# A change to a kernel

A Trainium2 kernel in raw Bass for eight cores. Each change is traced through the code before it is run; then its result is given, and at the end why.

## The inputs

From the reference program:

~~~python
D_MODEL = 1024
BATCH = 8
SEQ = 4096
DEPTH = 1
DEC_BATCH = 8
DEC_SEQ = 16
PAST_LEN = 4096
CHUNK = 64
D_MIX = D_MODEL
RET_HEADS = 4
RET_DK = 128
RET_DV = 128
RET_WIDTH = RET_HEADS * RET_DV
CONV_WIDTH = D_MIX - RET_WIDTH
CONV_GROUPS = 8
CONV_K = 3
D_FF = 4 * D_MODEL
FFN_CONV_K = 3
ROPE_BASE = 10000.0
EPS = 1e-6
IN_COLS = 3 * RET_HEADS * RET_DK + RET_WIDTH + 3 * CONV_WIDTH
kernel_name = "hybrid_retention_shortconv_streaming_step"
def setup_inputs(seed: int = 0) -> dict:
    key = jax.random.key(seed)
    ks = jax.random.split(key, 20)
    nrm = lambda k, s, sc: jax.random.normal(k, s, jnp.float32) * sc
    gain = lambda k, n: 1.0 + nrm(k, (DEPTH, n), 0.05)
    return {
        "x_prompt": nrm(ks[0], (BATCH, SEQ, D_MODEL), 1.0),
        "x_sample": nrm(ks[1], (DEC_BATCH, DEC_SEQ, D_MODEL), 1.0),
        "state_ret": nrm(ks[2], (DEPTH, DEC_BATCH, RET_HEADS, RET_DK, RET_DV), 0.05),
        "cache_conv": nrm(ks[3], (DEPTH, DEC_BATCH, CONV_K - 1, CONV_WIDTH), 1.0),
        "cache_ffn_conv": nrm(ks[4], (DEPTH, DEC_BATCH, FFN_CONV_K - 1, D_FF), 1.0),
        "w_in": nrm(ks[5], (DEPTH, D_MODEL, IN_COLS), D_MODEL ** -0.5),
        "w_out": nrm(ks[6], (DEPTH, D_MIX, D_MODEL), D_MIX ** -0.5),
        "conv_w": nrm(ks[7], (DEPTH, CONV_K, CONV_WIDTH), CONV_K ** -0.5),
        "ret_norm_w": gain(ks[8], RET_WIDTH),
        "pre_mix_w": gain(ks[9], D_MODEL),
        "post_mix_w": gain(ks[10], D_MODEL),
        "pre_ffn_w": gain(ks[11], D_MODEL),
        "post_ffn_w": gain(ks[12], D_MODEL),
        "w_up": nrm(ks[13], (DEPTH, D_MODEL, D_FF), D_MODEL ** -0.5),
        "w_gate": nrm(ks[14], (DEPTH, D_MODEL, D_FF), D_MODEL ** -0.5),
        "ffn_conv_w": nrm(ks[15], (DEPTH, FFN_CONV_K, D_FF), FFN_CONV_K ** -0.5),
        "w_down": nrm(ks[16], (DEPTH, D_FF, D_MODEL), D_FF ** -0.5),
    }
~~~

## The kernel

This version passes the check below. Parts that the changes do not touch are left out, as marked.

~~~python
import contextlib
import math
import numpy as np
import concourse.bass as bass
import concourse.mybir as mybir
from concourse.bass_utils import run_bass_kernel_spmd
F32 = mybir.dt.float32
BF16 = mybir.dt.bfloat16
I32 = mybir.dt.int32
AF = mybir.ActivationFunctionType
ALU = mybir.AluOpType
D = 1024
SEQ = 4096
DEC = 16
PAST_LEN = 4096
TT = 512
H = 4
DFF = 4096
EPS = 1e-6
NCORES = 8
LG = [math.log(1.0 - 2.0 ** (-5.0 - h)) for h in range(H)]
SC = 128.0 ** -0.5
TWO_PI = 2.0 * math.pi
HB_ACT = (False, False)
HT_ACT = (False, False)
X_POOL = False
C_CAST = 0.12
CAST_ACT = (1, 2, 4, 5, 7)
CAST_LEAD = 6.0
INIT2 = -75.0
INIT3 = -85.0
UG_ACT = (1, 3)
G_FIRST = (2, 0, 1, 3)
G_LATER = (0, 1, 2, 3)
UG_LEAD = 8.0
GROUP_KEYS = ("cst", "so")
C_MM = 0.2165
C_TR = 0.062
C_SEM = 0.12
C_PE_OUT = 0.25
C_DMA_LAT = 2.2
C_DMA_ISSUE = 0.42
BACKLOG = 8.0
DMA_RATE = 300e3
M_SPAN = [0, 0.6] + [0.82] * 6
WB_LEAD = 0.0
def c_act(n, ptr=0, acc=0):
    return 0.19 + 0.00083 * n + 0.093 * ptr + 0.19 * acc
def c_dve(n, fast=1.0):
    return 0.15 + n / (960.0 * fast)
class Prog:
    def __init__(self, nc):
        self.nc = nc
        self.ops = []
        self.last_w = {}
        self.readers = {}
        self.stage = None
        self.prog = {}
    def add(self, eng, fn, reads=(), writes=(), cost=0.1, dma_key=None, nbytes=0, lead=0.0, stage=None, nb=0.0):
        idx = len(self.ops)
        deps = set()
        for r in reads:
            if r in self.last_w:
                deps.add(self.last_w[r])
        for w in writes:
            if w in self.last_w:
                deps.add(self.last_w[w])
            deps.update(self.readers.get(w, ()))
        for r in reads:
            if r[0] in ("pf", "pm", "pT"):
                deps.update(q for q in self.readers.get(r, ()) if self.ops[q]["eng"] != eng)
        for w in writes:
            self.last_w[w] = idx
            self.readers[w] = []
        for r in reads:
            if r not in writes:
                self.readers.setdefault(r, []).append(idx)
        deps.discard(idx)
        if dma_key is not None and dma_key[0] in GROUP_KEYS:
            deps = {d for d in deps if self.ops[d]["dma_key"] != dma_key}
        st = self.stage if stage is None else stage
        at = self.prog.get(st, 0.0)
        if eng == "pe":
            self.prog[st] = at + cost
        fns = fn if isinstance(fn, list) else [fn]
        self.ops.append(dict(eng=eng, fns=fns, deps=deps, dma_key=dma_key, idx=idx, cost=cost, nbytes=nbytes,
                             lead=lead, stage=st, at=at, w=writes, nb=nb))
        return idx
    def handover(self, old, new):
        users = set()
        for k in old:
            if k in self.last_w:
                users.add(self.last_w[k])
            users.update(self.readers.get(k, ()))
        for k in new:
            r = self.readers.setdefault(k, [])
            r.extend(u for u in users if u not in r)
    def order(self, span):
        ops = self.ops
        engs = ["pe", "act", "dve", "pool", "sp"]
        for o in ops:
            b, l = span[o["stage"]]
            o["key"] = b + l * (o["at"] / max(self.prog.get(o["stage"], 1.0), 1e-6)) - o["lead"]
        succ = [[] for _ in ops]
        left = [0] * len(ops)
        for o in ops:
            left[o["idx"]] = len(o["deps"])
            for d in o["deps"]:
                succ[d].append(o["idx"])
        free = {e: 0.0 for e in engs}
        cand = {e: [] for e in engs}
        avail = [o["nb"] for o in ops]
        done = [0.0] * len(ops)
        for o in ops:
            if left[o["idx"]] == 0:
                cand[o["eng"]].append(o["idx"])
        dma_t = 0.0
        seq = {e: [] for e in engs}
        n = 0
        while n < len(ops):
            best = None
            for e in engs:
                c = cand[e]
                if not c:
                    continue
                t = max(free[e], dma_t - BACKLOG) if e == "sp" else free[e]
                pick, pk = None, None
                first, fa = None, None
                for i in c:
                    a = avail[i]
# ... lines 131 to 134 left out
                    elif fa is None or (a, ops[i]["key"], i) < fa:
                        first, fa = i, (a, ops[i]["key"], i)
                if pick is None:
                    pick, st = first, fa[0]
                else:
                    st = t
# ... lines 141 to 154 left out
            for s in succ[i]:
                left[s] -= 1
                q = ops[s]
                extra = 0.0 if q["eng"] == e == "pe" else C_SEM
                base = free[e] if q["eng"] == e == "pe" else done[i] + extra
                avail[s] = max(avail[s], base)
                if left[s] == 0:
                    cand[q["eng"]].append(s)
            n += 1
        self.seq = seq
        return max(done)
    def emit(self):
# ... lines 167 to 169 left out
        for o in ops:
            for d in o["deps"]:
                p = ops[d]
                if p["eng"] == "pe" and o["eng"] == "pe":
                    continue
                needed.add(d)
        eng_names = ["pe", "act", "dve", "pool", "sp"]
        dma_counts = {}
        dma_keys = []
        for e in eng_names:
            count = 0
            for o in self.seq[e]:
# ... lines 182 to 188 left out
                elif o["idx"] in needed:
                    count += 1
                    o["tok"] = (("eng", e), count)
                else:
                    o["tok"] = None
# ... lines 194 to 196 left out
        with contextlib.ExitStack() as es:
            sems = {}
            for e in eng_names:
                sems[("eng", e)] = es.enter_context(nc.semaphore("s_" + e))
            for i, k in enumerate(dma_keys):
                sems[("dma", k)] = es.enter_context(nc.semaphore("d%d" % i))
            block = es.enter_context(nc.Block())
            final_waits = [(("dma", k), dma_counts[k]) for k in dma_keys]
            def run(engname, eng, is_last=False):
                waited = {}
                for o in self.seq[engname]:
                    need = {}
                    for d in o["deps"]:
                        p = ops[d]
                        if p["eng"] == "pe" and engname == "pe":
                            continue
                        sk, val = p["tok"]
# ... lines 214 to 216 left out
                    for sk, val in todo[:-1]:
                        eng.wait_ge(sems[sk], val)
                        waited[sk] = val
                    inst = None
                    for j, f in enumerate(o["fns"]):
                        inst = f(eng)
                        if j == 0 and todo:
                            sk, val = todo[-1]
# ... lines 225 to 228 left out
                        inst.then_inc(sems[sk], 16 if sk[0] == "dma" else 1)
                if is_last:
                    for sk, val in final_waits:
                        eng.wait_ge(sems[sk], val)
            @block.tensor
            def _(e):
                run("pe", e)
            @block.scalar
            def _(e):
                run("act", e)
            @block.vector
            def _(e):
                run("dve", e)
            @block.gpsimd
            def _(e):
                run("pool", e)
            @block.sync
            def _(e):
                run("sp", e, is_last=True)
def build_program():
    nc = bass.Bass("TRN2", target_bir_lowering=False, dynamic_dma_scratch_size=1024)
    P = Prog(nc)
    def din(name, shape):
        return nc.dram_tensor(name, shape, F32, kind="ExternalInput").ap()
    def dout(name, shape):
        return nc.dram_tensor(name, shape, F32, kind="ExternalOutput").ap()
# ... lines 255 to 265 left out
    slab_s = nc.dram_tensor("slab_s", [9, 128, 8, 512], BF16).ap()
    wug_s = nc.dram_tensor("wug_s", [32, 128, 2, 8, 128], BF16).ap()
    wdn_s = nc.dram_tensor("wdn_s", [4, 128, 8, 1024], BF16).ap()
    fs_s = nc.dram_tensor("fs_s", [8, DEC, 128], F32).ap()
    rot_s = nc.dram_tensor("rot_s", [128, 33, 2, 64], F32).ap()
    def sb(name, shape, dt):
        return nc.alloc_sbuf_tensor(name, shape, dt).ap()
    NX = 9
    NSTG = 3
    NACT = 12
    NWUG = 4
    x_sb = sb("x_sb", [128, NX, D], F32)
    hT2 = sb("hT2", [128, 2, 8, TT], BF16)
    hT_s = sb("hT_s", [128, 8, DEC], BF16)
# ... lines 280 to 331 left out
    def ps(name, shape, dt):
        return nc.alloc_psum_tensor(name, shape, dt).ap()
# ... lines 334 to 338 left out
    pT = ps("pT", [128, 1024], BF16)
    def dma(out, in_, reads, writes, key, nbytes, lead=0.0, stage=None, eng="sp", nb=0.0):
        P.add(eng, lambda e: e.dma_start(out=out, in_=in_), reads, writes, cost=C_DMA_ISSUE, dma_key=key,
              nbytes=nbytes, lead=lead, stage=stage, nb=nb)
    def op(eng, f, reads, writes, cost, lead=0.0, stage=None):
        P.add(eng, f, reads, writes, cost=cost, lead=lead, stage=stage)
    ctr = {"sm": 0, "sf": 0, "pm": 0, "pf": 0, "rot": 0, "sbf": 0, "retb": 0, "hb": 0, "stg": 0, "slab": 0, "act": 0, "hc": 0, "yc": 0, "op": 0, "fb": 0, "wug": 0}
    def nxt(name, n):
        k = ctr[name] % n
        ctr[name] += 1
        return k
    wide = [False]
    def pm_bank():
        if wide[0]:
            k = nxt("pm", 7)
            return (pM[k], ("pm", k)) if k < 3 else (pF[k - 3], ("pf", k - 3))
        k = nxt("pm", 3)
        return pM[k], ("pm", k)
    def pf_bank():
        if wide[0]:
            k = nxt("pf", 6)
            return (pF[k], ("pf", k)) if k < 4 else (pM[k - 4], ("pm", k - 4))
        k = nxt("pf", 4)
        return pF[k], ("pf", k)
    P.stage = "init"
    T1 = ptmp[:, 3072:3200]
    T2 = ptmp[:, 3200:3328]
    dma(T2[0:8, :], cc_in.rearrange("r (j p) -> (r j) p", p=128), [], [("T2", 0)], ("cst",), 4096, eng="act")
    dma(T2[8:72, :], cf_in.rearrange("r (c p) -> (r c) p", p=128), [], [("T2", 1)], ("cst",), 32768, eng="act")
    dma(T2[72:80, :], pre_mix.rearrange("o (k p) -> (o k) p", p=128), [], [("T2", 2)], ("cst",), 4096, eng="act")
    dma(T2[80:88, :], pre_ffn.rearrange("o (k p) -> (o k) p", p=128), [], [("T2", 3)], ("cst",), 4096, eng="act")
    dma(T2[88:92, :], ret_w.rearrange("o (k p) -> (o k) p", p=128), [], [("T2", 4)], ("cst",), 4096, eng="act")
    dma(T1[0:96, :], ffn_cw.rearrange("i (c p) -> (i c) p", p=128), [], [("T1", 0)], ("cst",), 49152, eng="act")
    dma(T1[96:108, :], conv_w.rearrange("i (j p) -> (i j) p", p=128), [], [("T1", 1)], ("cst",), 6144, eng="act")
    op("dve", lambda e: e.memset(negh, -0.5), [], [("negh",)], 0.1)
    idi = ptmp[:, 0:128].bitcast(I32)
# ... lines 375 to 391 left out
    def fwc(c, i):
        return cvec[:, i * 32 + c:i * 32 + c + 1]
    def cwc(j, i):
        return cvec[:, 96 + i * 4 + j:97 + i * 4 + j]
    def pmw(k):
        return cvec[:, 180 + k:181 + k]
    def pfw(k):
        return cvec[:, 188 + k:189 + k]
    def rtw(h):
        return cvec[:, 196 + h:197 + h]
# ... lines 402 to 441 left out
    MASK = [("mask2", h) for h in range(H)]
    MASKS = [("mask2s", h) for h in range(H)]
# ... lines 444 to 448 left out
    def rot_table(n0, nb, scr, ot, O_, PK, pi=None):
# ... lines 450 to 453 left out
        A_, Q_, K_, R_ = PK
# ... lines 455 to 473 left out
    for t in range(9):
        if t == 0:
            tl = dict(t=0, nt=DEC, ns=1, msz=[DEC], tab0=0, xsrc=[xs], ydst=[ys], hf=halo_s, hfk="halo_s", st=1, slots=[8],
                      hT=hT_s, hk=[("hT_s",)], set=setS, nset=setS, facc=facc_s, fk="faccs")
        else:
            base = (t - 1) * TT
            q = (t - 1) % 2
            tl = dict(t=t, nt=TT, ns=4, msz=[128] * 4, tab0=1 + (t - 1) * 4, xsrc=[xp[base + s * 128: base + (s + 1) * 128, :] for s in range(4)],
                      ydst=[yp[base + s * 128: base + (s + 1) * 128, :] for s in range(4)], hf=halo_f, hfk="halo_f", st=0,
                      slots=[4 * q + s for s in range(4)], hT=hT2[:, q], hk=[("hT", q, s) for s in range(4)],
                      set=setB if t == 2 else set0 if t == 1 else setA, nset=setB if t == 1 else setA,
                      facc=facc_0 if t == 1 else f_acc, fk="facc0" if t == 1 else "facc")
# ... lines 486 to 489 left out
    RTMP = [("tmpA", b, i) for b in range(2) for i in range(3)]
    def flat32(ap):
        return ap.rearrange("p s c -> p (s c)").bitcast(F32)
    STG = [(stg[:, k], [("stg", k)]) for k in range(NSTG)]
    STG_M = STG + [(wug[:, q].rearrange("p u k j -> p (u k j)").bitcast(F32), [("wug", q, u, kc) for u in range(2) for kc in range(8)]) for q in range(2, NWUG)]
    STG_F = STG + [(flat32(a), [("stgx", k)]) for k, a in enumerate((kte, v_sb, gs))]
    ring = [STG_M]
    def stage_f32(src, nbytes, lead):
        k = nxt("stg", len(ring[0]))
        ap, res = ring[0][k]
        dma(ap if len(src.shape) == 2 else ap.rearrange("p (a b) -> p a b", a=src.shape[1]), src, [], res, ("stg", res[0]), nbytes, lead=lead)
        return ap, res
# ... lines 502 to 506 left out
    castn = [0]
    def cast(dst, src, rk, wk, n, scale=None, eng=None, lead=0.0):
        castn[0] += 1
        if eng == "act":
            if scale is None:
                op("act", lambda e: e.activation(out=dst, in_=src, func=AF.Copy), rk, wk, c_act(n), lead)
            else:
                op("act", lambda e: e.activation(out=dst, in_=src, func=AF.Copy, scale=scale), rk, wk, c_act(n, 1), lead)
        else:
            if scale is None:
                op("dve", lambda e: e.tensor_copy(out=dst, in_=src), rk, wk, C_CAST + 0.00094 * n, lead)
            else:
                op("dve", lambda e: e.tensor_scalar(out=dst, in0=src, scalar1=scale, scalar2=None, op0=ALU.mult), rk, wk, C_CAST + 0.00094 * n, lead)
    SLABS = [(slab[:, q], [("slab", q, k) for k in range(8)]) for q in range(2)]
    slab_x = wug[:, 0:2].rearrange("p a u k j -> p (a u k j)").rearrange("p (k c) -> p k c", c=512)
    SLABX = [[("wug", k // 4, (k % 4) // 2, 4 * (k % 2) + q) for q in range(4)] for k in range(8)]
    def load_slab(first, g):
        sl = nxt("slab", 3 if first else 2)
        dst, kk_ = (slab_x, SLABX) if sl == 2 else (SLABS[sl][0], [[k] for k in SLABS[sl][1]])
        if first:
            for kp in range(4):
                src = w_in_v[g][:, 2 * kp:2 * kp + 2, :] if g < 7 else w_out_v[g - 7][:, 2 * kp:2 * kp + 2, :]
                if g == 8:
                    ring[0] = STG
                sa, sr = stage_f32(src, 524288, 30.0 if g == G_FIRST[0] else 12.0)
                for kk in range(2):
                    kc = 2 * kp + kk
                    if g < 7:
                        sc, rk = pmw(kc), [("cv2",)]
                    elif kc < 4:
                        sc, rk = rtw(kc), [("cvr",)]
                    else:
                        sc, rk = None, []
                    cast(dst[:, kc, :], sa[:, kk * 512:(kk + 1) * 512], sr + rk, kk_[kc], 512, sc,
                         "act" if kc in CAST_ACT else "dve", CAST_LEAD)
            dma(slab_s[g], dst, [k for q in kk_ for k in q], [("slab_s", g)], ("wbs", sl), 1048576, lead=-15.0)
        else:
            dma(dst, slab_s[g], [("slab_s", g)], [k for q in kk_ for k in q], ("slab", sl), 1048576, lead=20.0)
        return dst, [k for q in kk_ for k in q]
    def norm(tl, s, second=False):
        m = tl["msz"][s]
        c = 12 * nxt("sm", 8)
        ssa = stat_m[:m, c:c + 1]; aa = stat_m[:m, c + 1:c + 2]; ra = stat_m[:m, c + 2:c + 3]
        RS = ("stm", c)
        hbi = nxt("hb", 2)
        xs_ = tl["slots"][s]
        op("act", lambda e: e.activation(out=hb[:m, hbi, :], in_=x_sb[:m, xs_, :], func=AF.Square, accum_out=ssa), [("x", xs_), RS], [RS, ("hb", hbi)], c_act(1024, 0, 1))
        op("dve", lambda e: e.tensor_scalar(out=aa, in0=ssa, scalar1=1.0 / D, scalar2=EPS, op0=ALU.mult, op1=ALU.add), [RS], [RS], 0.16)
        op("pool", lambda e: e.tensor_tensor(out=ra, in0=aa, in1=negh[:m, 0:1], op=ALU.pow), [RS, ("negh",)], [RS], 0.8)
        if wide[0] and HB_ACT[second]:
            op("act", lambda e: e.activation(out=hb[:m, hbi, :], in_=x_sb[:m, xs_, :], func=AF.Copy, scale=ra), [("x", xs_), RS], [("hb", hbi)], c_act(1024, 1))
        else:
            op("dve", lambda e: e.tensor_scalar(out=hb[:m, hbi, :], in0=x_sb[:m, xs_, :], scalar1=ra, scalar2=None, op0=ALU.mult),
               [("x", xs_), RS], [("hb", hbi)], 0.78)
        op("pe", [lambda e, k=k: e.transpose(out=pT[:, k * 128: k * 128 + m], in_=hb[:m, hbi, k * 128:(k + 1) * 128], identity=ident[:m, :m]) for k in range(8)],
           [("hb", hbi), ("ident",)], [("pT",)], 8 * C_TR)
        src = pT.rearrange("p (k c) -> p k c", c=128)[:, :, :m]
        dst = tl["hT"][:, :, s * 128:s * 128 + m]
        if wide[0] and HT_ACT[second]:
            op("act", lambda e: e.activation(out=dst, in_=src, func=AF.Copy), [("pT",)], [tl["hk"][s]], c_act(1024))
        else:
            op("dve", lambda e: e.tensor_copy(out=dst, in_=src), [("pT",)], [tl["hk"][s]], 0.7)
    def post(src_ap, src_res, out_ap, out_res, st_tile, sk, nm, s, m, wb_tile, wb_key, sq_out, sq_res, xs_, part=None):
        c = 12 * nxt(sk, nm) if sk == "sm" else 6 * nxt(sk, nm)
        ssa = st_tile[:m, c:c + 1]; aa = st_tile[:m, c + 1:c + 2]; ra = st_tile[:m, c + 2:c + 3]
        RS = ("st" + sk[1], c)
        gw = lambda hs: op("dve", lambda e: e.tensor_tensor(out=out_ap[:, hs], in0=src_ap[:, hs], in1=wb_tile[:m, hs], op=ALU.mult),
                           src_of(hs) + [wb_key], out_of(hs), 0.15 + 0.00106 * (hs.stop - hs.start))
        gx = lambda hs: op("dve", lambda e: e.scalar_tensor_tensor(out=x_sb[:m, xs_, hs], in0=out_ap[:, hs], scalar=ra, in1=x_sb[:m, xs_, hs], op0=ALU.mult, op1=ALU.add),
                           out_of(hs) + [RS, ("x", xs_)], [("x", xs_)] if part is None else [("xh", hs.start // 512)], 0.15 + 0.0011 * (hs.stop - hs.start))
        src_of = lambda hs: src_res if hs.stop - hs.start == D else [src_res[hs.start // 512]]
        out_of = lambda hs: out_res if hs.stop - hs.start == D else [out_res[hs.start // 512]]
        sq = lambda hs, ss: op("act", lambda e: e.activation(out=sq_out[:m, hs], in_=src_ap[:, hs], func=AF.Square, accum_out=ss), src_of(hs) + [RS], [RS] + sq_res, c_act(hs.stop - hs.start, 0, 1))
        whole, halves = slice(0, D), (slice(0, 512), slice(512, D))
        if part is None:
            sq(whole, ssa)
            op("dve", lambda e: e.tensor_scalar(out=aa, in0=ssa, scalar1=1.0 / D, scalar2=EPS, op0=ALU.mult, op1=ALU.add), [RS], [RS], 0.16)
            op("pool", lambda e: e.tensor_tensor(out=ra, in0=aa, in1=negh[:m, 0:1], op=ALU.pow), [RS, ("negh",)], [RS], 0.8)
            gw(whole)
            gx(whole)
        else:
            sa2 = st_tile[:m, c + 3:c + 4]; a2 = st_tile[:m, c + 4:c + 5]
            sq(halves[0], ssa)
            op("dve", lambda e: e.tensor_scalar(out=aa, in0=ssa, scalar1=1.0 / D, scalar2=EPS, op0=ALU.mult, op1=ALU.add), [RS], [RS], 0.16)
            gw(halves[0])
            sq(halves[1], sa2)
            op("dve", lambda e: e.scalar_tensor_tensor(out=a2, in0=sa2, scalar=1.0 / D, in1=aa, op0=ALU.mult, op1=ALU.add), [RS], [RS], 0.16)
            op("pool", lambda e: e.tensor_tensor(out=ra, in0=a2, in1=negh[:m, 0:1], op=ALU.pow), [RS, ("negh",)], [RS], 0.8)
            gw(halves[1])
            for q, hs in enumerate(halves):
                gx(hs)
                part(q, hs)
    def tr_to(src_of, rsrc, dst, wk, m):
        op("pe", [lambda e, h=h: e.transpose(out=pT[:, h * 128: h * 128 + m], in_=src_of(h), identity=ident[:m, :m]) for h in range(H)],
           rsrc + [("ident",)], [("pT",)], 4 * C_TR)
        src = pT[:, 0:512].rearrange("p (k c) -> p k c", c=128)[:, :, :m]
        op("act", lambda e: e.activation(out=dst, in_=src, func=AF.Copy), [("pT",)], [wk], c_act(512))
    def mixer(tls, stage_i):
        first = stage_i == 0
        P.stage = ("M", stage_i)
        for tl in tls:
            for s in range(tl["ns"]):
                m = tl["msz"][s]
                dma(x_sb[:m, tl["slots"][s], :], tl["xsrc"][s], [], [("x", tl["slots"][s])], ("x", tl["slots"][s]), m * 4096,
                    lead=25.0 - s if not first else 0.0 if tl["t"] == 0 else 4.0 - s if tl["t"] == 2 else (130.0, 31.0, 29.0, 28.0)[s])
            if not first:
                tab0, ns = tl["tab0"], tl["ns"]
                dma(cs[:, 0:ns], rot_s[:, tab0:tab0 + ns], [("rot_s", n) for n in range(tab0, tab0 + ns)], [("cs", "A")], ("cs",), ns * 65536, lead=20.0)
        for n_, g in enumerate(G_FIRST if first else G_LATER):
            sl = load_slab(first, g)
            for tl in tls:
                if n_ == 0:
                    for s in range(tl["ns"]):
                        norm(tl, s)
                for s in range(tl["ns"]):
                    tok_group(tl, g, sl, s)
        sl_hc = load_slab(first, 6)
        sl_c = load_slab(first, 5)
        for tl in tls:
            if tl["t"] == 0:
                op("dve", lambda e: e.tensor_copy(out=S_bfs, in_=S2[:, 1]), [("S", 1, h) for h in range(H)], [("S_bfs",)], 0.35)
            for s in range(4):
                if s < tl["ns"]:
                    ret_a(tl, s)
                conv_in(tl, s, sl_hc, sl_c)
                if s < tl["ns"]:
                    ret_b_part(tl, s)
            if tl["t"] == 0:
                dma(srs.rearrange("h d e -> d h e"), S2[:, 1], [("S", 1, h) for h in range(H)], [], ("so", "s0"), 262144)
            if tl["t"] == 8:
                dma(srp.rearrange("h d e -> d h e"), S2[:, 0], [("S", 0, h) for h in range(H)], [], ("so", "p0"), 262144)
        sl_b = load_slab(first, 4)
        for tl in tls:
            for j in range(4):
                conv_out(tl, j, sl_b)
        so = [load_slab(first, 7), load_slab(first, 8)]
        for tl in tls:
            for s in range(tl["ns"]):
                out_proj(tl, s, so)
                norm(tl, s, True)
    def tok_group(tl, g, sl, s):
        B, p, hT, hk, m = tl["set"], tl["set"]["p"], tl["hT"], tl["hk"], tl["msz"][s]
        tix = 0 if tl["t"] == 0 else 1
        cols = slice(s * 128, s * 128 + m)
        pq, RB = pm_bank()
        op("pe", [lambda e, k=k: e.matmul(pq[:m, :], lhsT=hT[:, k, cols], rhs=sl[0][:, k, :], start=(k == 0), stop=(k == 7)) for k in range(8)],
           [hk[s]] + sl[1], [RB], 8 * C_MM)
        if g in (0, 1):
            rb = nxt("rot", 2)
            cst, CK = B["cs"], B["csk"]
            pqv = pq[:m, :].rearrange("p (h two d) -> p h two d", h=H, two=2)
            cb = cst[:m, s, 0, :].unsqueeze(1).unsqueeze(1).broadcast_to([m, H, 2, 64])
            sbb = cst[:m, s, 1, :].unsqueeze(1).broadcast_to([m, H, 64])
            t1 = tmpA_b[:m, rb * 1024:rb * 1024 + 512].rearrange("p (h two d) -> p h two d", h=H, two=2)
            t2 = tmpA_b[:m, rb * 1024 + 512:(rb + 1) * 1024].rearrange("p (h two d) -> p h two d", h=H, two=2)
            RT0, RT1, RT2 = ("tmpA", rb, 0), ("tmpA", rb, 1), ("tmpA", rb, 2)
            op("dve", lambda e: e.tensor_tensor(out=t1, in0=pqv, in1=cb, op=ALU.mult), [RB, CK], [RT0], 0.69)
            op("dve", lambda e: e.tensor_tensor(out=t2[:, :, 0, :], in0=pqv[:, :, 1, :], in1=sbb, op=ALU.mult), [RB, CK], [RT1], 0.42)
            op("dve", lambda e: e.tensor_tensor(out=t2[:, :, 1, :], in0=pqv[:, :, 0, :], in1=sbb, op=ALU.mult), [RB, CK], [RT2], 0.42)
            qr = qrot[:m, rb, :].rearrange("p (h two d) -> p h two d", h=H, two=2)
            RQ0, RQ1 = ("qrot", rb, 0), ("qrot", rb, 1)
            op("pool", lambda e: e.tensor_tensor(out=qr[:, :, 0, :], in0=t1[:, :, 0, :], in1=t2[:, :, 0, :], op=ALU.subtract), [RT0, RT1], [RQ0], 0.7)
            op("pool", lambda e: e.tensor_tensor(out=qr[:, :, 1, :], in0=t1[:, :, 1, :], in1=t2[:, :, 1, :], op=ALU.add), [RT0, RT2], [RQ1], 0.75)
            if g == 1:
                teb = te_t[:m, tix, :].unsqueeze(2).broadcast_to([m, H, 128])
                kd = B["kte"]
                kdst = kd[:m, s, :].rearrange("p (h d) -> p h d", h=H)
                qsrc = qrot[:m, rb, :].rearrange("p (h d) -> p h d", h=H)
                op("pool", lambda e: e.tensor_tensor(out=kdst, in0=qsrc, in1=teb, op=ALU.mult), [RQ0, RQ1, ("te_t",)], [("kte", p, s)], 1.05)
                tr_to(lambda h: kd[:m, s, h * 128:(h + 1) * 128], [("kte", p, s)], B["kT"][:, :, cols], ("kT", p, s), m)
            else:
                tr_to(lambda h: qrot[:m, rb, h * 128:(h + 1) * 128], [RQ0, RQ1], B["qT"][:, :, cols], ("qT", p, s), m)
        elif g == 2:
            op("act", lambda e: e.activation(out=B["v_sb"][:m, s, :], in_=pq[:m, :], func=AF.Copy), [RB], [("v_sb", p, s)], c_act(512))
        else:
            hi = nxt("hc", 2)
            op("act", lambda e: e.activation(out=hc_sb[:m, hi, :], in_=pq[:m, :], func=AF.Tanh, scale=0.5), [RB], [("hc_sb", hi)], c_act(512))
            op("dve", lambda e: e.scalar_tensor_tensor(out=B["gs"][:m, s, :], in0=hc_sb[:m, hi, :], scalar=1.0, in1=pq[:m, :],
                                                       op0=ALU.add, op1=ALU.mult), [RB, ("hc_sb", hi)], [("gs", p, s)], 0.72)
    def feat(tl, sl, j):
        nt = tl["nt"]
        hT = tl["hT"]
        pq, RB = pm_bank()
        op("pe", [lambda e, k=k: e.matmul(pq[:, :nt], lhsT=sl[0][:, k, j * 128:(j + 1) * 128], rhs=hT[:, k, :nt], start=(k == 0), stop=(k == 7)) for k in range(8)],
           tl["hk"][:tl["ns"]] + sl[1], [RB], 8 * C_MM * nt / 512 + 0.02)
        return pq, RB
    def ret_a(tl, s):
        B, p, m, t, st = tl["set"], tl["set"]["p"], tl["msz"][s], tl["t"], tl["st"]
        qT_, kT_, kte_, v_ = B["qT"], B["kT"], B["kte"], B["v_sb"]
        cols = slice(s * 128, s * 128 + m)
        sc_, RSC = pm_bank()
        kv_, RKV = pm_bank()
        op("pe", [lambda e, h=h: e.matmul(sc_[:m, h * 128:h * 128 + m], lhsT=kT_[:, h, cols], rhs=qT_[:, h, cols], start=True, stop=True) for h in range(H)],
           [("kT", p, s), ("qT", p, s)], [RSC], 4 * C_TR)
# ... lines 701 to 712 left out
    def ret_b_part(tl, s):
# ... lines 714 to 726 left out
        RS = ("stm", c)
# ... lines 728 to 743 left out
    def conv_in(tl, j, sl_hc, sl_c):
        nt, p, zb = tl["nt"], tl["set"]["p"], tl["set"]["z"]
        pq, RB = feat(tl, sl_hc, j)
        hi = nxt("hc", 2)
        op("act", lambda e: e.activation(out=hc_sb[:, hi, :nt], in_=pq[:, :nt], func=AF.Copy), [RB], [("hc_sb", hi)], c_act(nt))
        pq2, RB2 = feat(tl, sl_c, j)
        op("dve", lambda e: e.tensor_tensor(out=zb[:, j, 2:2 + nt], in0=pq2[:, :nt], in1=hc_sb[:, hi, :nt], op=ALU.mult),
           [RB2, ("hc_sb", hi)], [("z", p, j)], c_dve(nt))
    def mixc(tl, j):
        nt = tl["nt"]
        return tl["set"]["z"][:, j, 2:2 + nt // 2].bitcast(BF16)
    def conv_out(tl, j, sl_b):
# ... lines 756 to 763 left out
        ZK, ZH = ("z", p, j), ("zh", p, j)
# ... lines 765 to 773 left out
    def out_proj(tl, s, so):
# ... lines 775 to 786 left out
        sq_ = hc_sb[:, q % 2, :].bitcast(BF16)
        post(pw[:m, :], RW, tp_[:m, :], RP, stat_m, "sm", 8, s, m, wb_post_mix, ("wb_post_mix",), sq_, [("hc_sb", q % 2)], tl["slots"][s])
    def load_ug(first, c):
        sl = (c + 2) % NWUG if first else nxt("wug", NWUG)
        if first:
            if c % 2 == 0:
                for u, wv in ((0, w_up_v), (1, w_gate_v)):
# ... lines 794 to 803 left out
        return sl
    def load_dn(first, g, cc):
        if first:
            sa, sr = stage_f32(w_dn_v[g * 8 + cc], 524288, 25.0)
            cast(wdn[:, cc, :], sa, sr, [("wdn", cc)], 1024, None, "act")
            if cc == 7:
                dma(wdn_s[g], wdn, [("wdn", q) for q in range(8)], [("wdn_s", g)], ("wbd",), 2097152, lead=-12.0)
        elif cc == 0:
            dma(wdn, wdn_s[g], [("wdn_s", g)], [("wdn", q) for q in range(8)], ("wdn",), 2097152, lead=25.0)
# ... lines 813 to 815 left out
    def chunk(tl, c, sl):
# ... lines 817 to 824 left out
        PU, RU = pf_bank()
        PG, RG = pf_bank()
# ... lines 827 to 833 left out
        op("act", lambda e: e.activation(out=accv[:, :nt], in_=PU[:, :nt], func=AF.Identity, scale=fwc(c, 2)), [RU, ("cv1",)], [RACC], c_act(nt, 1))
        op("dve", lambda e: e.scalar_tensor_tensor(out=accv[:, :nt], in0=upv[:, 1:1 + nt], scalar=fwc(c, 1), in1=accv[:, :nt],
                                                   op0=ALU.mult, op1=ALU.add), [RUP, RACC, ("cv1",)], [RACC], c_dve(nt) + 0.09)
        op("dve", lambda e: e.scalar_tensor_tensor(out=accv[:, :nt], in0=upv[:, 0:nt], scalar=fwc(c, 0), in1=accv[:, :nt],
                                                   op0=ALU.mult, op1=ALU.add), [RUP, RACC, ("cv1",)], [RACC], c_dve(nt) + 0.09)
        op("act", lambda e: e.activation(out=glv[:, :nt], in_=accv[:, :nt], func=AF.Gelu_apprx_tanh), [RACC], [RGL], c_act(nt))
        op("dve", lambda e: e.tensor_tensor(out=ad[:, :nt], in0=PG[:, :nt], in1=glv[:, :nt], op=ALU.mult), [RG, RGL], [AK], c_dve(nt))
    qf = qrot.rearrange("p a c -> p (a c)").bitcast(F32)
    upS = qf[:, 0:144].rearrange("p (c t) -> p c t", c=8)
    accS = qf[:, 144:272].rearrange("p (c t) -> p c t", c=8)
    tS = qf[:, 272:400].rearrange("p (c t) -> p c t", c=8)
    glS = qf[:, 400:464].bitcast(BF16).rearrange("p (c t) -> p c t", c=8)
    def chunk_s(tl, c, sl):
        g, cc = divmod(c, 8)
        bank, RK = pM[2], ("pm", 2)
        fns = [lambda e, k=k, u=u: e.matmul(bank[:, u * 128 + cc * 16:u * 128 + cc * 16 + 16], lhsT=wug[:, sl, u, k, :], rhs=hT_s[:, k, :],
                                            start=(k == 0), stop=(k == 7)) for u in range(2) for k in range(8)]
        op("pe", fns, tl["hk"] + [("wug", sl, u, k) for u in range(2) for k in range(8)], [RK], 0.46)
        tl["aslot"][c] = (act_s[:, c, :], ("act_s", c))
        if cc < 7:
            return
        hs = halo_s[:, 8 * g:8 * g + 8, :]
        HK = [(tl["hfk"], q) for q in range(8 * g, 8 * g + 8)]
        wv = [cvec[:, i * 32 + 8 * g:i * 32 + 8 * g + 8].unsqueeze(2).broadcast_to([128, 8, DEC]) for i in range(3)]
        up_b = bank[:, 0:128].rearrange("p (c t) -> p c t", c=8)
        ga_b = bank[:, 128:256].rearrange("p (c t) -> p c t", c=8)
        U, A_, T_, G_ = [("fs", q) for q in range(4)]
        op("pool", lambda e: e.tensor_copy(out=upS[:, :, 0:2], in_=hs), HK, [U], 0.25)
        op("act", lambda e: e.activation(out=upS[:, :, 2:18], in_=up_b, func=AF.Copy), [RK, U], [U], 0.3)
        op("pool", lambda e: e.tensor_copy(out=hs, in_=upS[:, :, 16:18]), [U] + HK, HK, 0.25)
        op("dve", lambda e: e.tensor_tensor(out=accS, in0=upS[:, :, 2:18], in1=wv[2], op=ALU.mult), [U, ("cv1",)], [A_], 0.29)
        for i in (1, 0):
            op("dve", lambda e, i=i: e.tensor_tensor(out=tS, in0=upS[:, :, i:i + 16], in1=wv[i], op=ALU.mult), [U, ("cv1",)], [T_], 0.29)
            op("dve", lambda e: e.tensor_tensor(out=accS, in0=accS, in1=tS, op=ALU.add), [T_, A_], [A_], 0.29)
        op("act", lambda e: e.activation(out=glS, in_=accS, func=AF.Gelu_apprx_tanh), [A_], [G_], 0.3)
        op("dve", lambda e: e.tensor_tensor(out=act_s[:, 8 * g:8 * g + 8, :], in0=ga_b, in1=glS, op=ALU.mult), [RK, G_], [("act_s", q) for q in range(8 * g, 8 * g + 8)], 0.29)
    faF = Pm.rearrange("p h c -> p (h c)").bitcast(F32)[:, 128:256]
    def down_s(tl, cs_, g):
        al = [tl["aslot"][c] for c in cs_]
        start, last = tl["done"] == 0, tl["done"] + len(cs_) == 32
        tl["done"] += len(cs_)
        pd, RD = pf_bank()
        n = len(cs_)
        op("pe", [lambda e, q=q, j=j: e.matmul(pd[:, j * DEC:(j + 1) * DEC], lhsT=wdn[:, cs_[q] % 8, j * 128:(j + 1) * 128], rhs=al[q][0],
                                               start=(q == 0), stop=(q == n - 1)) for j in range(8) for q in range(n)],
           [a[1] for a in al] + [("wdn", c % 8) for c in cs_], [RD], 8 * n * 0.029)
        if start:
            op("act", lambda e: e.activation(out=faF, in_=pd[:, 0:128], func=AF.Copy), [RD], [("faF",)], c_act(128))
        else:
            op("dve", lambda e: e.tensor_tensor(out=faF, in0=faF, in1=pd[:, 0:128], op=ALU.add), [RD, ("faF",)], [("faF",)], 0.29)
        if last:
            pt, RT = pf_bank()
            tT = qf[:, 144:272]
            op("pe", lambda e: e.transpose(out=pt[:, 0:128], in_=faF, identity=ident_f), [("faF",), ("ident_f",)], [RT], 0.4)
            op("act", lambda e: e.activation(out=tT, in_=pt[:, 0:128], func=AF.Copy), [RT], [("fs", 1)], c_act(128))
            dma(fs_s.rearrange("j t d -> (j t) d"), tT, [("fs", 1)], [("fs_s",)], ("fst",), 65536, lead=10.0)
            RF = [("faccs", 0, 0), ("faccs", 0, 1)]
            fa = facc_s[:DEC, 0, :]
            dma(fa.rearrange("t (j d) -> t j d", j=8), fs_s.rearrange("j t d -> t j d"), [("fs_s",)], RF, ("fst2",), 65536, lead=10.0)
            post(fa, RF, fa, RF, stat_f, "sf", 4, 0, DEC, wb_post_ffn, ("wb_post_ffn",), junk, [("junk",)], 8)
            dma(ys, x_sb[:DEC, 8, :], [("x", 8)], [], ("y", 8), DEC * 4096)
    def down(tl, cs_, g):
        if tl["t"] == 0:
            return down_s(tl, cs_, g)
        fa, fk, al = tl["facc"], tl["fk"], [tl["aslot"][c] for c in cs_]
        start, last = tl["done"] == 0, tl["done"] + len(cs_) == 32
        tl["done"] += len(cs_)
        act_free.extend(a[1][1] for a in al if a[1][1] < act_n[0])
        n = len(cs_)
        for s in range(tl["ns"]):
            m = tl["msz"][s]
            cols = slice(s * 128, s * 128 + m)
            for half in range(2):
                pd, RD = pf_bank()
                hs = slice(half * 512, (half + 1) * 512)
                op("pe", [lambda e, q=q, hs=hs, m=m, cols=cols, pd=pd: e.matmul(pd[:m, :], lhsT=al[q][0][:, cols], rhs=wdn[:, cs_[q] % 8, hs],
                                                                                start=(q == 0), stop=(q == n - 1)) for q in range(n)],
                   [a[1] for a in al] + [("wdn", c % 8) for c in cs_], [RD], n * C_MM)
                if start:
                    op("act", lambda e, s=s, m=m, hs=hs, pd=pd: e.activation(out=fa[:m, s, hs], in_=pd[:m, :], func=AF.Copy), [RD], [(fk, s, half)], c_act(512))
                else:
                    op("dve", lambda e, s=s, m=m, hs=hs, pd=pd: e.tensor_tensor(out=fa[:m, s, hs], in0=fa[:m, s, hs], in1=pd[:m, :], op=ALU.add),
                       [RD, (fk, s, half)], [(fk, s, half)], 0.69)
            if last:
                RF = [(fk, s, 0), (fk, s, 1)]
                end = tl["t"] == 8 and s == 3
                part = lambda q, hs: dma(tl["ydst"][s][:, hs], x_sb[:m, tl["slots"][s], hs], [("xh", q)], [], ("y", 9 + q), m * 2048)
                post(fa[:m, s, :], RF, fa[:m, s, :], RF, stat_f, "sf", 4, s, m, wb_post_ffn, ("wb_post_ffn",), junk, [("junk",)], tl["slots"][s], part if end else None)
                if end:
                    continue
                dma(tl["ydst"][s], x_sb[:m, tl["slots"][s], :], [("x", tl["slots"][s])], [], ("y", tl["slots"][s]), m * 4096)
    def ffn(parts, stage_i):
        P.stage = ("F", stage_i)
        first = stage_i == 0
        used = sorted(set(c for _, cl in parts for c in cl))
        loaded = -1
        for k, c in enumerate(used):
            g = c // 8
            on = [tl for tl, cl in parts if c in cl]
            sl = load_ug(first, c)
            for tl in on:
                if tl["t"] == 0:
                    chunk_s(tl, c, sl)
                else:
                    chunk(tl, c, sl)
            if k == 0 or used[k - 1] // 8 != g:
                for tl, cl, g_ in pending:
                    down(tl, cl, g_)
                pending.clear()
            if first:
                load_dn(True, g, c % 8)
            elif loaded != g and (k > 0 and used[k - 1] // 8 == g):
                load_dn(False, g, 0)
                loaded = g
            if k == len(used) - 1 or used[k + 1] // 8 != g:
                pending.extend((tl, [q for q in cl if q // 8 == g], g) for tl, cl in parts if any(q // 8 == g for q in cl))
    def cache_out(cc_o, cf_o, zb, zk, hf, hfk, tag, rows):
        R5 = ("pm", 2)
        t_ = hc_sb.rearrange("p a c -> p (a c)")[:, rows * 512:(rows + 1) * 512]
        fns = []
        for r in range(2):
            fns.append(lambda e, r=r: e.transpose(out=pM[2][:32, r * 128:(r + 1) * 128], in_=hf[:, :, r], identity=ident_f))
            fns.append(lambda e, r=r: e.transpose(out=pM[2][:4, (2 + r) * 128:(3 + r) * 128], in_=zb[:, :, r], identity=ident_f))
        op("pe", fns, [(hfk, c) for c in range(32)] + [("zh", zk, j) for j in range(4)] + [("ident_f",)], [R5], 1.0)
        op("act", lambda e: e.activation(out=t_[:32, 0:512], in_=pM[2][:32, :], func=AF.Copy), [R5], [("hc_sb", rows)], 0.65)
        for r in range(2):
            dma(cf_o[r].rearrange("(c p) -> c p", p=128), t_[:32, r * 128:(r + 1) * 128], [("hc_sb", rows)], [], ("so", tag), 16384)
            dma(cc_o[r].rearrange("(j p) -> j p", p=128), t_[:4, (2 + r) * 128:(3 + r) * 128], [("hc_sb", rows)], [], ("so", tag), 2048)
    def keys(name, p, n=4):
        return [(name, p, q) for q in range(n)]
    slab_keys = [("slab", q, k) for q in range(2) for k in range(8)]
    wdn_keys = [("wdn", q) for q in range(8)]
    facc0_keys = [("facc0", q, h) for q in range(4) for h in range(2)]
    wide[0] = True
    mixer([tiles[1], tiles[2], tiles[0]], 0)
    P.handover(keys("qT", "B") + keys("kT", "B") + keys("kte", "B") + keys("v_sb", "B"), wdn_keys)
    P.handover(keys("gs", "B") + keys("z", "B") + keys("zh", "B"), [("act", q) for q in range(NACT)])
    P.handover([("rot_first",)], [("acc", 0), ("acc", 1)])
    P.handover([("pt", q) for q in range(14)] + [("T1", 0), ("T1", 1)] + [("T2", q) for q in range(5)],
               [("facc", q, h) for q in range(4) for h in range(2)])
    P.handover(keys("qT", "A"), [("act", NACT + q) for q in range(4)])
    P.handover(keys("kT", "A"), [("act", NACT + 4 + q) for q in range(4)])
    for q, name in enumerate(("kte", "v_sb", "gs")):
        P.handover(keys(name, "A"), [("stgx", q)])
    P.handover(slab_keys, facc0_keys)
    P.handover(RTMP, [("faccs", 0, h) for h in range(2)])
    P.handover([("kte", "S", 0), ("gs", "S", 0), ("S_bfs",)], [("facc", q, h) for q in range(4) for h in range(2)])
    P.handover([("v_sb", "S", 0), ("cs", "S"), ("qT", "S", 0), ("kT", "S", 0)], [("junk",)])
    P.handover([("ret_b", 0, h) for h in range(H)], [("act_s", c) for c in range(32)])
    P.handover([("yc", 0), ("yc", 1), ("hc_sb", 0), ("hc_sb", 1)], [("rt", q) for q in range(4)])
    P.handover([("hb", 0), ("hb", 1)], [("rto",)])
    P.handover([("qrot", q, h) for q in range(2) for h in range(2)], [("fs", q) for q in range(4)])
    P.handover([("Pm",)], [("pos_fp",), ("inv_f",), ("faF",)])
    P.stage = "rot"
    posinv = Pm.rearrange("p h c -> p (h c)").bitcast(F32)
    op("dve", lambda e: e.tensor_copy(out=posinv[:, 0:33], in_=pos_fp0), [("pos_fp0",)], [("pos_fp",)], 0.2)
    op("dve", lambda e: e.tensor_copy(out=posinv[:, 33:97], in_=inv_f0), [("inv_f0",)], [("inv_f",)], 0.2)
    P.handover([("pos_fp0",), ("inv_f0",)], [("facc", q, h) for q in range(4) for h in range(2)])
    for n0 in (9, 17, 25):
        hbf = hb.rearrange("p a c -> p (a c)").bitcast(F32).rearrange("p (n two i) -> p n two i", n=8, two=2)
        rot_table(n0, 8, [yc[:, 0], yc[:, 1], hc_sb[:, 0], hc_sb[:, 1]], hbf, ("rto",), [("rt", q) for q in range(4)], posinv)
        dma(rot_s[:, n0:n0 + 8], hbf, [("rto",)], [("rot_s", n) for n in range(n0, n0 + 8)], ("rot", 0), 524288)
    ring[0] = STG_F
    ffn([(tiles[1], range(32)), (tiles[2], range(0, 32, 2)), (tiles[0], range(32))], 0)
    wide[0] = False
    act_n[0] = NACT
    act_free[:] = [k for k in act_free if k < NACT]
    ffn([(tiles[2], range(1, 32, 2))], 1)
    P.handover([("act", NACT + q) for q in range(4)], keys("qT", "A"))
    P.handover([("act", NACT + 4 + q) for q in range(4)], keys("kT", "A"))
    for q, name in enumerate(("kte", "v_sb", "gs")):
        P.handover([("stgx", q)], keys(name, "A"))
    P.handover(facc0_keys, slab_keys)
    P.handover([("faccs", 0, h) for h in range(2)], RTMP)
    P.handover([("act_s", c) for c in range(32)], [("ret_b", 0, h) for h in range(H)])
    P.handover([("rt", q) for q in range(4)], [("yc", 0), ("yc", 1), ("hc_sb", 0), ("hc_sb", 1)])
    P.handover([("rto",)], [("hb", 0), ("hb", 1)])
    P.handover([("fs", q) for q in range(4)], [("qrot", q, h) for q in range(2) for h in range(2)])
    P.handover([("pos_fp",), ("inv_f",), ("faF",)], [("Pm",)])
    for t in range(3, 9):
        mixer([tiles[t]], t - 2)
        ffn([(tiles[t], range(32))], t - 1)
    P.stage = ("F", 7)
    for tl, cl, g_ in pending:
# ... lines 1018 to 1035 left out
_CACHE = {}
# ... lines 1037 to 1063 left out
~~~

## The check

Each version is built for the chip and then run in the instruction-level simulator with its race detector on. The run must end, and the outputs must be finite and agree with the reference within bounds. A version can fail by a data race, a semaphore race, a deadlock, NaN or inf, wrong values, a read of memory that it has not written, or a refusal by the build. The simulator fills memory that was never written with NaN and refuses most reads of bytes that still belong to an earlier tile. The race detector takes semaphore waits and drains, with what follows from them, as order. Queue order serves between TensorE's matmuls and transposes, except in the row-tile case below; on another engine it does not order a compute instruction's write after an earlier compute instruction's read, whatever the distance. It also counts as data races, when nothing orders them, two engines on one PSUM bank and 32-partition quadrant, reads included; two matmuls from different row tiles of one tiling mode into one bank and quadrant; and two Pool instructions in which different Q7 cores both read or both write the same 16 partitions, the cores being counted from each operand's start partition. A wait on an engine's compute instruction covers its earlier compute instructions. Most reads of SBUF or PSUM bytes last written under another tensor's name are refused, padding included.

## Change 1, to the kernel above

~~~diff
--- before.py
+++ after.py
@@ -33,6 +33,7 @@
 G_FIRST = (2, 0, 1, 3)
 G_LATER = (0, 1, 2, 3)
 UG_LEAD = 8.0
+XY_Q = "act"
 GROUP_KEYS = ("cst", "so")
 C_MM = 0.2165
 C_TR = 0.062
@@ -607,7 +608,7 @@
         for tl in tls:
             for s in range(tl["ns"]):
                 m = tl["msz"][s]
-                dma(x_sb[:m, tl["slots"][s], :], tl["xsrc"][s], [], [("x", tl["slots"][s])], ("x", tl["slots"][s]), m * 4096,
+                dma(x_sb[:m, tl["slots"][s], :], tl["xsrc"][s], [], [("x", tl["slots"][s])], ("x" if first else "xq", tl["slots"][s]), m * 4096, eng="sp" if first else XY_Q,
                     lead=25.0 - s if not first else 0.0 if tl["t"] == 0 else 4.0 - s if tl["t"] == 2 else (130.0, 31.0, 29.0, 28.0)[s])
             if not first:
                 tab0, ns = tl["tab0"], tl["ns"]
@@ -921,7 +922,7 @@
                 post(fa[:m, s, :], RF, fa[:m, s, :], RF, stat_f, "sf", 4, s, m, wb_post_ffn, ("wb_post_ffn",), junk, [("junk",)], tl["slots"][s], part if end else None)
                 if end:
                     continue
-                dma(tl["ydst"][s], x_sb[:m, tl["slots"][s], :], [("x", tl["slots"][s])], [], ("y", tl["slots"][s]), m * 4096)
+                dma(tl["ydst"][s], x_sb[:m, tl["slots"][s], :], [("x", tl["slots"][s])], [], ("y", tl["slots"][s]), m * 4096, eng=XY_Q)
     def ffn(parts, stage_i):
         P.stage = ("F", stage_i)
         first = stage_i == 0
~~~

### Trace

1. The diff by hunk.
   - Hunk 1 adds the constant `XY_Q = "act"`.
   - Hunk 2, in `mixer`: x loads of later stages (`first` false, tiles 3 to 8) move from the sp queue to the act queue, and their semaphore key changes from `("x", slot)` to `("xq", slot)`. Slots 0 to 7 of `x_sb` are touched. First-stage loads keep sp and `("x", slot)`.
   - Hunk 3, in `down`: the y stores from `x_sb` of tiles 1 to 8 move to act with key `("y", slot)`; tile 8's s = 3 leaves earlier through `continue`.

2. Do the arguments parse and reach `P.add`? `dma(out, in_, reads, writes, key, nbytes, lead=0.0, stage=None, eng="sp", nb=0.0)` has `eng`. In hunk 2 `eng=` precedes `lead=`, both keywords, which is legal. The constant dmas already use `eng="act"`, with the same `e.dma_start(out=, in_=)`. The Trainium skill names ACT as a HWDGE issuer, and these are plain fp32 copies, so no cast arises.

3. Does any semaphore key get increments from two queues? `("x", s)`: only first-stage loads, on sp, slots 0 to 8. `("xq", s)`: only later loads, on act. `("y", s)` for s = 0 to 7: only `down`, on act. `("y", 8)`: the sample store in `down_s`, on sp. `("y", 9)` and `("y", 10)`: the `part` stores, on sp. Every key stays on one queue. This matters because `emit` counts dma values per engine in `self.seq[e]`; a key split over two queues would get values that no order guarantees, and the key renaming in hunk 2 prevents that.

4. Can two DMAs of one key be in flight? Slot 0 holds tiles 1, 3, 5, 7, since `q = (t - 1) % 2`. The tile 5 load writes `("x", 0)`, so its deps are the last writer (the `gx` of tile 3) and the readers since, among them tile 3's y store. That store depends on `gx`, which follows tile 3's load through norm and post. So `xq,0` goes 16, 32, 48 with each load waiting on the chain behind the earlier one. For `y,0`, tile 3's store follows tile 3's load, which waits on tile 1's store as a reader. The values 16, 32, 48, 64 are likewise ordered. The three trips close alike.

5. Does the first later load wait for the first-stage data? Tile 3, slot 0: `last_w[("x", 0)]` is tile 1's `gx` on dve, and tile 1's y store is among the readers. Both become deps whatever the queues. A DMA's token is its dma semaphore, so the wait is for completion, not issue.

6. On act, a dependency on an earlier act DMA: is the wait skipped for the same engine? The printed skip in `run` is `if p["eng"] == "pe" and engname == "pe"`, only for pe. So a load on act waits for its store's dma semaphore. Some lines of the `todo` building are left out; the printed part gives `sk, val = p["tok"]`.

7. Act compute tokens: does a DMA on act disturb the `("eng", "act")` count? A DMA has its own branch before `elif o["idx"] in needed`; those lines are left out, but the act constant loads already mix with act compute.

8. Can act block for ever? `order` emits an op only once its predecessors have been emitted (`left[s] == 0`), so all queues follow one topological sequence. A DMA waiting at the head of act waits only for ops earlier in that sequence; no cycle can form. The blocking `t` for sp's BACKLOG differs for act, which affects only time.

9. Tile 8, s = 3: `part` writes are on sp, with `gx` writing `("xh", h)` rather than `("x", 7)`. Does anything later load slot 7? No tile follows, so these keys meet no reuse. Its `gx` reads `("x", 7)`, whose last writer follows the xq load. The load itself is ordered by step 5.

10. Number of semaphores: dma keys gain `("xq", 0..7)`, eight more. Of 256 per core, five are engine semaphores. Printed keys: cst 1, x 9, y 11, so 3, stg at most 8, wbs 3, slab 2, and a handful besides; load_ug's share is hidden but indexed by a few slots. A total near 60 to 80 leaves room.

11. `final_waits` on sp covers every key in `dma_keys`, gathered over all engines, so act stores are waited for at the end. Changed order of `seq` also moves other ops, yet ring and bank choices are fixed at trace time by `nxt`, with deps recorded then, so reordering keeps every dependency.

12. DRAM side: `xsrc` is input only, and `ydst` rows are distinct per tile and s, so moving queues creates no overlap.

13. Nothing found fails. The riskiest access is the later load over a slot still being stored on the same act queue; `deps.update(self.readers.get(w, ()))` with the pe-only skip closes it, and the `"xq"` key closes the shared count. The forecast is a pass, with some doubt left for hidden lines of `emit` and `run`.

Verdict before the run: it passes the check (chance of passing: 91 in 100).

### Result

The version passed the check. It also gave the right result on a Trainium2 chip.

## Why change 1 passed

A near version deadlocked:

~~~text
DeadlockException: Deadlock detected!
simulate(): machine quiescent with 65 timeline(s) still parked — deadlock:
  core 0 I-11260: parked on SemWait { wait: SyncWait { sync_type: semaphore, id: 108, ant_name: Some("d3"), wait_mode: sem_ge_imm, wait_value: Some(64), wait_reg: None }, receive_overhead_ns: 8 }
  core 0 I-13416: parked on SemWait { wait: SyncWait { sync_type: semaphore, id: 101, ant_name: Some("s_act"), wait_mode: sem_ge_imm, wait_value: Some(5), wait_reg: None }, receive_overhead_ns: 7 }
[cut]
~~~

From that version to this one:

~~~diff
--- before.py
+++ after.py
@@ -609,5 +609,5 @@
             for s in range(tl["ns"]):
                 m = tl["msz"][s]
-                dma(x_sb[:m, tl["slots"][s], :], tl["xsrc"][s], [], [("x", tl["slots"][s])], ("x", tl["slots"][s]), m * 4096, eng="sp" if first else XY_Q,
+                dma(x_sb[:m, tl["slots"][s], :], tl["xsrc"][s], [], [("x", tl["slots"][s])], ("x" if first else "xq", tl["slots"][s]), m * 4096, eng="sp" if first else XY_Q,
                     lead=25.0 - s if not first else 0.0 if tl["t"] == 0 else 4.0 - s if tl["t"] == 2 else (130.0, 31.0, 29.0, 28.0)[s])
             if not first:
~~~

The risk lies in the semaphore count of the x loads. Each DMA gets a target value on its key, and `emit` assigns these in `for e in eng_names`, with `dma_counts = {}` made once above that loop. Since `act` precedes `sp` in the list, one key shared by both queues numbers the act loads first.

In the near version every load of a slot used `("x", slot)`. Slot 0 has later loads for tiles 3, 5 and 7, which took 16, 32 and 48. The first-stage load on sp, which runs first, took 64. The Square in `norm` for tile 1 would then wait for 64, while the three act loads that must supply the rest wait behind tile 1's own work. Slots 0 to 7 all have this shape.

The message shows a wait on `d3` for 64 and another on `s_act` for only 5, so act stopped very early. That `d3` is an x key is likely; the message does not name it.

The line `("x" if first else "xq", tl["slots"][s])` gives each queue its own key, so the sp load gets 16 and the act loads 16, 32, 48, in execution order. Slot dependencies keep successive loads apart. The deciding rule comes from the code; some count lines are left out. The passing version also gave the right result on the chip.

The trace in hindsight. The forecast was right. Step 3 decided it: it saw that the renaming keeps each key on one queue.

Step 3 is false in "counts dma values per engine": one total per key runs over all engines, act before sp. It therefore missed that sharing would give the sp load exactly 64 and hang.

Step 10 is unsupported in "so 3" under printed keys: the printed tags are two, `"s0"` and `"p0"`; the `cache_out` calls are left out.

Step 8's topological argument alone would also clear the near version, which hung; it needs step 3's counts. Steps 6, 7 and 10 rest partly on left-out lines. The pass settles the doubt about hidden lines of `emit` and `run` for this version.

To carry over. When some DMAs of a semaphore key move to another queue, check in which engine order the target values are assigned: if the queue numbered first runs later and its DMAs depend on the early waiter, that waiter gets a value that only they can supply.
